# A change to a kernel

A Trainium2 kernel in Tile. Each change is traced through the code before it is run; then its result is given, and at the end why.

## The inputs

From the reference program:

~~~python
D_MODEL = 1024
BATCH = 1
SEQ = 512
DEPTH = 2
CHUNK = 64
Q_BLOCK = 128
N_MIXERS = 2
MEM_LEN = 256
MEM_WIDTH = D_MODEL // 4
MEM_HEADS = 4
MEM_HEAD_DIM = MEM_WIDTH // MEM_HEADS
TOKEN_WIDTH = D_MODEL - MEM_WIDTH
MIX_WIDTH = TOKEN_WIDTH + MEM_WIDTH
DIFF_HEAD_DIM = 64
DIFF_HEADS = TOKEN_WIDTH // (2 * DIFF_HEAD_DIM)
DIFF_PROJ = 3 * TOKEN_WIDTH + MEM_WIDTH
GLA_HEADS = 4
GLA_V_DIM = TOKEN_WIDTH // GLA_HEADS
GLA_K_DIM = GLA_V_DIM // 2
GLA_GATE_RANK = 16
GLA_GATE_TAU = 16.0
GLA_PROJ = 2 * GLA_HEADS * GLA_K_DIM + 2 * TOKEN_WIDTH + GLA_GATE_RANK + MEM_WIDTH
REL_BUCKETS = 32
REL_MAX_DIST = 128
D_FF = ((8 * D_MODEL // 3 + 127) // 128) * 128
CONV_WIDTH = 3
EPS = 1e-6
N_DIFF_LAYERS = (DEPTH + N_MIXERS - 1) // N_MIXERS
N_GLA_LAYERS = DEPTH // N_MIXERS
kernel_name = 'hybrid_diffattn_gla_memxattn_convffn'
_drawn_inputs = setup_inputs
def setup_inputs(seed: int = 0) -> dict:
    key = jax.random.key(seed)
    ks = jax.random.split(key, 21)
    f32 = jnp.float32
    def nrm(k, shape, scale):
        return jax.random.normal(k, shape, f32) * scale
    def gain(k, shape):
        return 1.0 + 0.05 * jax.random.normal(k, shape, f32)
    return {
        'x': nrm(ks[0], (BATCH, SEQ, D_MODEL), 1.0),
        'mem': nrm(ks[1], (BATCH, MEM_LEN, D_MODEL), 1.0),
        'rel_bias': nrm(ks[2], (REL_BUCKETS, DIFF_HEADS), 0.5),
        'attn_norm': gain(ks[3], (DEPTH, D_MODEL)),
        'ffn_norm': gain(ks[4], (DEPTH, D_MODEL)),
        'mem_norm': gain(ks[5], (DEPTH, D_MODEL)),
        'w_in_diff': nrm(ks[6], (N_DIFF_LAYERS, D_MODEL, DIFF_PROJ), D_MODEL ** -0.5),
        'diff_qk_norm': gain(ks[7], (N_DIFF_LAYERS, 2, DIFF_HEAD_DIM)),
        'diff_lambda': nrm(ks[8], (N_DIFF_LAYERS, 4, DIFF_HEAD_DIM), 0.1),
        'diff_out_norm': gain(ks[9], (N_DIFF_LAYERS, 2 * DIFF_HEAD_DIM)),
        'w_in_gla': nrm(ks[10], (N_GLA_LAYERS, D_MODEL, GLA_PROJ), D_MODEL ** -0.5),
        'gla_gate_w': nrm(ks[11], (N_GLA_LAYERS, GLA_GATE_RANK, GLA_HEADS * GLA_K_DIM), GLA_GATE_RANK ** -0.5),
        'gla_gate_b': nrm(ks[12], (N_GLA_LAYERS, GLA_HEADS * GLA_K_DIM), 0.1),
        'gla_out_norm': gain(ks[13], (N_GLA_LAYERS, GLA_V_DIM)),
        'w_mem_kv': nrm(ks[14], (DEPTH, D_MODEL, 2 * MEM_WIDTH), D_MODEL ** -0.5),
        'mem_qk_norm': gain(ks[15], (DEPTH, 2, MEM_HEAD_DIM)),
        'w_out': nrm(ks[16], (DEPTH, MIX_WIDTH, D_MODEL), MIX_WIDTH ** -0.5),
        'w_up': nrm(ks[17], (DEPTH, D_MODEL, 2 * D_FF), D_MODEL ** -0.5),
        'conv_w': nrm(ks[18], (DEPTH, CONV_WIDTH, 2 * D_FF), CONV_WIDTH ** -0.5),
        'conv_b': nrm(ks[19], (DEPTH, 2 * D_FF), 0.02),
        'w_down': nrm(ks[20], (DEPTH, D_FF, D_MODEL), D_FF ** -0.5),
    }
def setup_inputs(seed=0):
    import zlib
    import numpy as np
    out = dict(_drawn_inputs(seed))
    spreads = {}
    factors = {'mem_norm': 8.0,
     'gla_gate_b': 3.493,
     'gla_out_norm': 12.316,
     'mem_qk_norm': 8.0,
     'conv_b': 2.956}
    for name, (base, spread) in spreads.items():
        noise = np.random.default_rng([zlib.crc32(name.encode()), seed]).standard_normal(out[name].shape)
        drawn = base * np.exp(spread * noise) if base else spread * noise
        out[name] = __import__('jax').numpy.asarray(drawn.astype(out[name].dtype))
    for name, factor in factors.items():
        out[name] = (out[name] * factor).astype(out[name].dtype)
    return out
~~~

## The kernel

This version passes the check below.

~~~python
import math
from collections import deque
from contextlib import ExitStack
import concourse.bass as bass
import concourse.tile as tile
from concourse import mybir
from concourse._compat import with_exitstack
F32 = mybir.dt.float32
F32R = mybir.dt.float32r
I32 = mybir.dt.int32
AF = mybir.ActivationFunctionType
ALU = mybir.AluOpType
AX = mybir.AxisListType
PSUM = bass.MemoryType.PSUM
DRAM = bass.MemoryType.DRAM
D = 1024
S = 512
KT = D // 128
NB = S // 128
MEM = 256
DFF = 2816
NJ = 2 * DFF // 128
EPS = 1e-6
LAM_INIT = 0.8 - 0.6 * math.exp(-0.3 * 0)
WTILE = 1024
HALVES = (6, 5)
XS = 40
WB = 5
class Filler:
    def __init__(self):
        self.q = deque()
        self.credit = 0.0
    def add(self, cost, fn):
        self.q.append((cost, fn))
    def mark(self, name):
        self.q.append((0.0, name))
    def _pop(self):
        cost, fn = self.q.popleft()
        if isinstance(fn, str):
            return fn
        fn()
        self.credit -= cost
        return None
    def fill(self, us):
        self.credit = min(self.credit, 0.0) + us
        while self.q and (self.credit > 0 or isinstance(self.q[0][1], str)):
            self._pop()
    def need(self, name):
        if any(fn == name for _, fn in self.q):
            while self._pop() != name:
                pass
    def flush(self):
        while self.q:
            self._pop()
        self.credit = 0.0
@with_exitstack
def trunk(ctx, tc, x, mem, rel_bias, attn_norm, ffn_norm, mem_norm, w_in_diff, diff_qk_norm,
          diff_lambda, diff_out_norm, w_in_gla, gla_gate_w, gla_gate_b, gla_out_norm, w_mem_kv,
          mem_qk_norm, w_out, w_up, conv_w, conv_b, w_down, consts, onehot, out):
    nc = tc.nc
    mm = nc.tensor.matmul
    V, A, G = nc.vector, nc.scalar, nc.gpsimd
    perm = ctx.enter_context(tc.tile_pool(name="perm", bufs=1))
    xs = ctx.enter_context(tc.tile_pool(name="xs", bufs=1))
    wp = ctx.enter_context(tc.tile_pool(name="wp", bufs=2))
    cp = ctx.enter_context(tc.tile_pool(name="cp", bufs=4))
    ps = ctx.enter_context(tc.tile_pool(name="ps", bufs=2, space=PSUM))
    dr = ctx.enter_context(tc.tile_pool(name="dr", bufs=1, space=DRAM))
    ctx.enter_context(tc.manual_schedule(engines={mybir.EngineType.PE}))
    def bank(tag):
        return ps.tile([128, 512], F32, name=f"ps_{tag}", tag=tag)
    def xtile():
        return xs.tile([128, S], F32, name="xt", tag="xs", bufs=XS)
    def split_tiles(pool=None, tag="xs", bufs=XS):
        pool = pool or xs
        return (pool.tile([128, S], F32R, name=tag + "h", tag=tag, bufs=bufs),
                pool.tile([128, S], F32R, name=tag + "l", tag=tag, bufs=bufs))
    def small(name, bufs=None):
        return cp.tile([128, 16], F32, name=name, tag=name, bufs=bufs)
    def blk(b, w=128):
        return slice(w * b, w * b + w)
    C = perm.tile([128, 768], F32, name="C")
    ident, U, BEU = C[:, 0:128], C[:, 128:256], C[:, 256:384]
    MP, MF = C[:, 384:512].bitcast(I32), C[:, 512:640].bitcast(I32)
    ones = C[:, 640:768]
    A.dma_start(C, consts)
    eps = perm.tile([128, 1], F32, name="eps")
    V.memset(eps, EPS)
    def transpose(dst, src):
        n = src.shape[0]
        nc.tensor.transpose(dst, src, ident[:n, :n])
    def tables(name):
        tc.keep_in_program_order(A.preload_act_table_set(name))
    def newton(v, y, t):
        V.tensor_mul(t, y, y)
        V.scalar_tensor_tensor(t, t, -0.5, v, op0=ALU.mult, op1=ALU.mult)
        V.scalar_tensor_tensor(y, t, 1.5, y, op0=ALU.add, op1=ALU.mult)
    def rsqrt(src, n, inv, on_dve=False, y=None):
        v, t = small("rs_v")[:, :n], small("rs_t")[:, :n]
        y = small("rs_y")[:, :n] if y is None else y
        V.tensor_scalar(v, src, inv, EPS, op0=ALU.mult, op1=ALU.add)
        if on_dve:
            V.tensor_scalar(t.bitcast(I32), v.bitcast(I32), 1, None, op0=ALU.logical_shift_right)
            V.tensor_scalar(y.bitcast(I32), t.bitcast(I32), -1.0, 1597463007.0, op0=ALU.mult, op1=ALU.add)
            newton(v, y, t)
            newton(v, y, t)
        else:
            A.activation(y, src, AF.Ln, scale=inv, bias=eps)
            A.activation(y, y, AF.Exp, scale=-0.5)
        newton(v, y, t)
        return y
    plan, made = [], []
    K8 = tuple(range(KT))
    PASS = ((0, 1, 2, 6, 7), (3, 4, 5))
    def piece(key, src, ks, *ranges):
        plan.append((key, src, ks, ranges))
    for l in range(2):
        piece(("kv", l), w_mem_kv[l], K8, (0, 512))
    for l in range(2):
        if l == 0:
            w = w_in_diff[0]
            piece(("qk", 0), w, K8, (0, 256), (768, 1024))
            piece(("vm", 0), w, K8, (1536, 1792), (2304, 2560))
            piece(("qk", 1), w, K8, (256, 512), (1024, 1280))
            piece(("v", 1), w, K8, (1792, 2304))
            piece(("qk", 2), w, K8, (512, 768), (1280, 1536))
        else:
            w = w_in_gla[0]
            piece(("gm", 1), w, K8, (2304, 2576))
            for c in range(5):
                piece(("g", c), w, K8, (512 * c, min(512 * c + 512, 2304)))
        for i, ks in enumerate(PASS):
            for c in range(4):
                piece(("o", l, i, c), w_out[l], ks, (256 * c, 256 * c + 256))
        base = 0
        for nq in HALVES:
            for q in range(base, base + nq):
                piece(("ua", l, q), w_up[l], K8, (256 * q, 256 * q + 256))
                piece(("ug", l, q), w_up[l], K8, (DFF + 256 * q, DFF + 256 * q + 256))
            for c in range(4):
                piece(("dn", l, base, c), w_down[l], tuple(range(2 * base, 2 * base + 2 * nq)),
                      (256 * c, 256 * c + 256))
            base += nq
    def make_piece():
        key, src, ks, ranges = plan[len(made)]
        src = src.rearrange("(k p) n -> p k n", p=128)
        w = sum(b - a for a, b in ranges)
        step = WTILE // w
        parts = []
        for i in range(0, len(ks), step):
            kk = ks[i:i + step]
            n = len(kk)
            raw, = (wp.tile([128, WTILE], F32, name="raw", tag="raw", bufs=3)[:, :n * w].rearrange(
                "p (k n) -> p k n", k=n),)
            hi, lo = (wp.tile([128, WTILE], F32R, name=t, tag=t, bufs=WB)[:, :n * w].rearrange(
                "p (k n) -> p k n", k=n) for t in ("whi", "wlo"))
            at = 0
            for c0, c1 in ranges:
                j = 0
                while j < n:
                    e = j + 1
                    while e < n and kk[e] == kk[e - 1] + 1:
                        e += 1
                    nc.sync.dma_start(raw[:, j:e, at:at + c1 - c0], src[:, kk[j]:kk[j] + e - j, c0:c1])
                    j = e
                at += c1 - c0
            A.copy(hi, raw)
            V.tensor_sub(lo, raw, hi.bitcast(F32))
            parts += [(hi[:, j], lo[:, j]) for j in range(n)]
        made.append(parts)
    used = [0]
    def weights(key):
        i = used[0]
        assert plan[i][0] == key, (plan[i][0], key)
        while len(made) < min(i + 2, len(plan)):
            make_piece()
        used[0] += 1
        parts, made[i] = made[i], None
        return parts
    def split(hi, lo, src, gain):
        A.activation(hi, src, AF.Copy, scale=gain)
        V.scalar_tensor_tensor(lo, src, gain, hi.bitcast(F32), op0=ALU.mult, op1=ALU.subtract)
    F = Filler()
    def gemm(sh, sl, nb, key, w, evac, hook=None):
        got, open_ = [], {}
        def unit(b, k0, k1):
            if not got:
                got.extend(weights(key))
            if k0 == 0:
                open_[b] = bank("mm")[:, :w]
            p = open_[b]
            for k in range(k0, k1):
                hi, lo = got[k]
                mm(p, sh[k][:, blk(b)], hi, start=k == 0, stop=False)
                mm(p, sh[k][:, blk(b)], lo, start=False, stop=False)
                mm(p, sl[k][:, blk(b)], hi, start=False, stop=k == KT - 1)
            if k1 == KT:
                if hook is not None and b == 0:
                    hook()
                evac(b, open_.pop(b))
        for b in range(nb):
            for k in range(0, KT, 2):
                F.add(6 * w / 2370.0, lambda b=b, k=k: unit(b, k, k + 2))
    def product(p, parts, n, pairs, ids=None):
        for i in range(len(parts)) if ids is None else ids:
            (hi, lo), (bh, bl) = parts[i], pairs[i]
            mm(p, hi[:, blk(n)], bh, start=i == 0, stop=False)
            mm(p, hi[:, blk(n)], bl, start=False, stop=False)
            mm(p, lo[:, blk(n)], bh, start=False, stop=i == len(parts) - 1)
    xT = [None] * KT
    xh, xl = [None] * KT, [None] * KT
    xres = dr.tile([KT, 128, S], F32, name="xres")
    bias_d = dr.tile([6, 128, 640], F32, name="bias_d")
    cols_a = perm.tile([128, 32], F32, name="cols_a")
    cols = perm.tile([128, 32], F32, name="cols")
    cv = [perm.tile([128, 4, NJ], F32, name=f"cv{l}") for l in range(2)]
    gw = perm.tile([17, 384], F32, name="gw")
    nlam = perm.tile([128, 1], F32, name="nlam")
    kmT = [perm.tile([128, 2, MEM], F32, name=f"kmT{l}") for l in range(2)]
    vm = [perm.tile([128, 2, MEM], F32, name=f"vm{l}") for l in range(2)]
    r_x = perm.tile([128, 3, 4], F32, name="r_x")
    r_mem = perm.tile([128, 2], F32, name="r_mem")
    def col(i, t=cols):
        return t[:, i:i + 1]
    c_attn = lambda l, k: col(8 * l + k, cols_a)
    c_mem = lambda l, k: col(16 + 8 * l + k, cols_a)
    c_ffn = lambda l, k: col(8 * l + k)
    c_dq, c_dk = col(16), col(17)
    c_mq = lambda l: col(18 + 2 * l)
    c_mk = lambda l: col(19 + 2 * l)
    c_do = col(22)
    c_go = lambda t: col(23 + t)
    def group_norm(pool, y, nb, ng, d, on_dve=False):
        ss = small("ss")
        for b in range(0, nb, 2):
            sq = xtile()[:, :2 * ng * d]
            A.activation(sq, y[:, b:b + 2].rearrange("p b n -> p (b n)"), AF.Square)
            V.reduce_sum(ss[:, b * ng:(b + 2) * ng], sq.rearrange("p (g d) -> p g d", d=d), axis=AX.X)
        r = rsqrt(ss[:, :nb * ng], nb * ng, 1.0 / d, on_dve)
        yv = y.rearrange("p b (g d) -> p (b g) d", d=d)
        V.tensor_mul(yv, yv, r.unsqueeze(2).to_broadcast([128, nb * ng, d]))
    tables("natural_log_exp_and_others")
    with tc.tile_pool(name="ini", bufs=1) as ip:
        rows_a = ip.tile([32, 128], F32, name="rows_a")
        rows = ip.tile([26, 128], F32, name="rows")
        mt = ip.tile([128, 2, D], F32, name="mt")
        xt = ip.tile([128, NB, D], F32, name="xt_in")
        for b in range(2):
            nc.sync.dma_start(mt[:, b], mem[0, blk(b)])
        A.dma_start(rows_a[16:32], mem_norm.rearrange("l (k p) -> (l k) p", p=128))
        A.dma_start(rows_a[0:16], attn_norm.rearrange("l (k p) -> (l k) p", p=128))
        make_piece()
        for b in range(NB):
            nc.sync.dma_start(xt[:, b], x[0, blk(b)])
        make_piece()
        G.dma_start(rows[0:16], ffn_norm.rearrange("l (k p) -> (l k) p", p=128))
        for c in range(2):
            G.dma_start(rows[16:18, blk(c, 64)], diff_qk_norm[0])
            G.dma_start(rows[18:22, blk(c, 64)], mem_qk_norm.rearrange("l j d -> (l j) d"))
        G.dma_start(rows[22:23], diff_out_norm)
        G.dma_start(rows[23:24], gla_out_norm[:, 0:128])
        G.dma_start(rows[24:25, 0:64], gla_out_norm[:, 128:192])
        G.dma_start(rows[24:25, 64:128], gla_out_norm[:, 0:64])
        G.dma_start(rows[25:26], gla_out_norm[:, 64:192])
        G.dma_start(gw[0:16], gla_gate_w[0])
        G.dma_start(gw[16:17], gla_gate_b)
        memT = ip.tile([128, KT, MEM], F32, name="memT")
        junk = ip.tile([128, D], F32, name="junk")
        p = bank("lg")
        transpose(p[:, :32], rows_a)
        V.tensor_copy(cols_a, p[:, :32])
        def mem_operands(l, src):
            hs, ls = [], []
            for k in range(KT):
                if k % 2 == 0:
                    mh, ml = split_tiles()
                c = blk(k % 2, 256)
                hs.append(mh[:, c])
                ls.append(ml[:, c])
                split(hs[k], ls[k], src(k), c_mem(l, k))
            return hs, ls
        pm = []
        def mem_features(k):
            if k % 2 == 0:
                p = bank(("tp", "lg", "sm")[k // 2 % 3])
                for j in range(2):
                    for b in range(2):
                        transpose(p[:, 256 * j + 128 * b:256 * j + 128 * b + 128], mt[:, b, blk(k + j)])
                pm.append(p)
            return pm[k // 2][:, blk(k % 2, 256)]
        m0 = mem_operands(0, mem_features)
        for i in range(4):
            A.copy(memT[:, 2 * i:2 * i + 2].rearrange("p a b -> p (a b)"), pm[i])
        ssm = small("ss")
        for b in range(2):
            A.activation(junk, mt[:, b], AF.Square, accum_out=ssm[:, b:b + 1])
        rsqrt(ssm[:, :2], 2, 1.0 / D, y=r_mem)
        def mem_kv(l, ops):
            km = xtile().rearrange("p (b n) -> p b n", b=2)
            def ev(b, p):
                A.activation(km[:, b], p[:, :256], AF.Copy, scale=r_mem[:, b:b + 1])
                A.activation(vm[l][:, b], p[:, 256:], AF.Copy, scale=r_mem[:, b:b + 1])
            def keys():
                p = bank("lg")
                for hp in range(2):
                    for b in range(2):
                        transpose(p[:, 256 * hp + 128 * b:256 * hp + 128 * b + 128], km[:, b, blk(hp)])
                A.activation(kmT[l].rearrange("p a b -> p (a b)"), p, AF.Copy, scale=c_mk(l))
            gemm(*ops, 2, ("kv", l), 512, ev)
            F.add(0.0, lambda: group_norm(None, km, 2, 4, 64))
            return keys
        keys = [mem_kv(0, m0)]
        F.fill(5.0)
        ssx = small("ss")
        for k in range(KT):
            p = bank("tp")
            for b in range(NB):
                transpose(p[:, blk(b)], xt[:, b, blk(k)])
            xh[k], xl[k] = split_tiles()
            split(xh[k], xl[k], p, c_attn(0, k))
            xT[k] = xtile()
            A.copy(xT[k], p)
            G.dma_start(xres[k], xT[k])
            if k == 1:
                keys.append(mem_kv(1, mem_operands(1, lambda k: memT[:, k])))
            F.fill(1.9)
        for b in range(NB):
            A.activation(junk, xt[:, b], AF.Square, accum_out=ssx[:, b:b + 1])
        rsqrt(ssx[:, :NB], NB, 1.0 / D, y=r_x[:, 0])
        p = bank("lg")
        transpose(p[:, :26], rows)
        V.tensor_copy(cols[:, :26], p[:, :26])
        for c in (c_dq, c_mq(0), c_mq(1)):
            V.tensor_scalar_mul(c, c, 0.125)
        V.tensor_scalar_mul(c_do, c_do, 1.0 - LAM_INIT)
        for t in range(3):
            V.tensor_scalar_mul(c_go(t), c_go(t), 0.5)
        F.flush()
    def bias_and_lambda(pool):
        rb = xtile()[:32, :6]
        lv, lp = xtile()[:, :256], xtile()[:, :128].rearrange("p (a b) -> p a b", a=2)
        l2 = small("l2")[:, :2]
        nc.sync.dma_start(rb, rel_bias)
        parts = []
        for c in (slice(0, 512), slice(512, 640)):
            n = c.stop - c.start
            oh = xtile()[:32, :n]
            nc.sync.dma_start(oh, onehot[:, c])
            parts.append((c, n, oh))
        nc.sync.dma_start(lv, diff_lambda[0].rearrange("a b -> (a b)").partition_broadcast(128))
        def run():
            for c, n, oh in parts:
                p = bank("lg")
                mm(p[:6, :n], rb, oh, start=True, stop=True)
                bs = xtile()[:6, :n]
                V.tensor_copy(bs, p[:6, :n])
                nc.sync.dma_start(bias_d[:, :, c], bs.unsqueeze(1).to_broadcast([6, 128, n]))
            lv4 = lv.rearrange("p (a c b) -> p a c b", a=2, c=2)
            V.tensor_mul(lp, lv4[:, :, 0], lv4[:, :, 1])
            V.reduce_sum(l2, lp, axis=AX.X)
            A.activation(l2, l2, AF.Exp)
            V.scalar_tensor_tensor(nlam, l2[:, 1:2], -LAM_INIT, l2[:, 0:1], op0=ALU.add, op1=ALU.subtract)
        return run
    def conv_rows(pool, l):
        cw = conv_w[l].rearrange("t (j p) -> (t j) p", p=128)
        cr = [pool.tile([88, 128], F32, name="cr", bufs=4) for _ in range(2)]
        nc.sync.dma_start(cr[0], cw[0:88])
        nc.sync.dma_start(cr[1][0:44], cw[88:132])
        nc.sync.dma_start(cr[1][44:88], conv_b[l].rearrange("(j p) -> j p", p=128))
        return cr
    def conv_columns(cr, l):
        p = bank("tp")
        for q in range(2):
            transpose(p[:, blk(q, 88)], cr[q])
        V.tensor_copy(cv[l].rearrange("p a b -> p (a b)"), p[:, :176])
    class MemAttn:
        def __init__(self, pool, l, qm, mix, on_dve):
            self.pool, self.l, self.qm, self.mix, self.on_dve = pool, l, qm, mix, on_dve
            self.live = {}
        def norm(self):
            group_norm(self.pool, self.qm, NB, 4, 64, self.on_dve)
        def queries(self):
            self.qT = [xtile() for _ in range(2)]
            for hp in range(2):
                p = bank("tp")
                for b in range(NB):
                    transpose(p[:, blk(b)], self.qm[:, b, blk(hp)])
                A.activation(self.qT[hp], p, AF.Copy, scale=c_mq(self.l))
        def logits(self, u):
            b, j = divmod(u, 2)
            if j == 0:
                self.sm = small("smm")
            pl = bank("lg")
            hh = blk(j, 64)
            for hp in range(2):
                mm(pl[:, blk(hp, 256)], self.qT[hp][hh, blk(b)], kmT[self.l][hh, hp], start=True, stop=True)
            nm = small("nmm")
            V.tensor_reduce(nm[:, :2], pl.rearrange("p (a b) -> p a b", a=2), axis=AX.X, op=ALU.max, negate=True)
            pe = xtile()
            for hp in range(2):
                A.activation(pe[:, blk(hp, 256)], pl[:, blk(hp, 256)], AF.Exp, bias=nm[:, hp:hp + 1],
                             accum_out=self.sm[:, 2 * hp + j:2 * hp + j + 1])
            self.live[u] = pe, self.sm
        def turn(self, u):
            pe, sm = self.live[u]
            pt = bank("tp")
            for t in range(4):
                transpose(pt[:, blk(t)], pe[:, blk(t)])
            pT = xtile()
            V.tensor_copy(pT, pt)
            self.live[u] = pT, sm
        def values(self, u):
            b, j = divmod(u, 2)
            pT, sm = self.live.pop(u)
            if j == 0:
                self.po = bank("sm")
            po = self.po
            for hp in range(2):
                h = 2 * hp + j
                for kb in range(2):
                    mm(po[:, blk(h, 64)], pT[:, blk(2 * hp + kb)], vm[self.l][:, kb, blk(h, 64)],
                       start=kb == 0, stop=kb == 1)
            if j:
                rc = small("rcm")
                V.reciprocal(rc[:, :4], sm[:, :4])
                V.tensor_mul(self.qm[:, b].rearrange("p (h d) -> p h d", d=64),
                             po[:, :256].rearrange("p (h d) -> p h d", d=64),
                             rc[:, :4].unsqueeze(2).to_broadcast([128, 4, 64]))
        def finish(self):
            for hp in range(2):
                p = bank("tp")
                for b in range(NB):
                    transpose(p[:, blk(b)], self.qm[:, b, blk(hp)])
                mh, ml = split_tiles()
                split(mh, ml, p, 1.0)
                self.mix[6 + hp] = (mh, ml)
        def slot(self, t):
            if 0 <= t - 2 < 8:
                self.values(t - 2)
            if 0 <= t < 8:
                self.logits(t)
            if 0 <= t - 1 < 8:
                self.turn(t - 1)
            if t == 11:
                self.finish()
    def diff_layer(pool, mix):
        r = r_x[:, 0]
        qm = pool.tile([128, NB, MEM], F32, name="qm", bufs=1)
        v0 = pool.tile([128, NB, 256], F32, name="v0", bufs=1)
        v12 = pool.tile([128, NB, 512], F32, name="v12", bufs=1)
        vs = [v0, v12[:, :, 0:256], v12[:, :, 256:512]]
        qk = {}
        def halves(d0, d1):
            def ev(b, p):
                A.activation(d0[:, b], p[:, :256], AF.Copy, scale=r[:, b:b + 1])
                A.activation(d1[:, b], p[:, 256:], AF.Copy, scale=r[:, b:b + 1])
            return ev
        def project_qk(pr):
            qk[pr] = (pool.tile([128, NB, 256], F32, name="qs", bufs=1),
                      pool.tile([128, NB, 256], F32, name="ks", bufs=1))
            gemm(xh, xl, NB, ("qk", pr), 512, halves(*qk[pr]))
            F.mark(f"qk{pr}")
        heads = {}
        def norms(pr):
            F.need(f"qk{pr}")
            for t in qk[pr]:
                group_norm(pool, t, NB, 4, 64)
        def prepare(h):
            pr, j = divmod(h, 2)
            t2 = []
            for src, g, nm in zip(qk[pr], (c_dq, c_dk), ("qT", "kT")):
                dst = pool.tile([128, S], F32, name=nm, bufs=3)
                p = bank("tp")
                for b in range(NB):
                    transpose(p[:, blk(b)], src[:, b, blk(j)])
                A.activation(dst, p, AF.Copy, scale=g)
                t2.append(dst)
            sm = cp.tile([128, 16], F32, name="smd", tag="smd")
            heads[h] = dict(q=t2[0], k=t2[1], s2=sm.rearrange("p (m b) -> p m b", b=8),
                            nm=small("nmd"), rc=small("rcd"), v=vs[pr], j=j)
        live = {}
        def logits(u):
            h, i = divmod(u, 4)
            H = heads[h]
            nk = 128 * (i + 1)
            s2, nm, rc = H["s2"], H["nm"], H["rc"]
            if i == 0:
                bt = H["bt"] = pool.tile([128, S], F32, name="bt", bufs=2)
                src = bass.AP(tensor=bias_d.tensor, offset=bias_d[h].offset + 127, ap=[[639, 128], [1, 512]])
                nc.sync.dma_start(bt, src)
                G.memset(bt[0:64, 448:512], -1e30)
            e = []
            for m in range(2):
                hh = blk(m, 64)
                pl = bank("lg")
                mm(pl[:, :nk], H["q"][hh, blk(i)], H["k"][hh, :nk], start=True, stop=True)
                em = xtile()
                n1 = nm[:, 2 * i + m:2 * i + m + 1]
                V.tensor_tensor_reduce(
                    out=em[:, :nk], in0=pl[:, :nk], in1=H["bt"][:, 384 - 128 * i:512], scale=-1.0,
                    scalar=1e38, op0=ALU.add, op1=ALU.min, accum_out=n1)
                A.activation(em[:, :nk], em[:, :nk], AF.Exp, scale=-1.0, bias=n1,
                             accum_out=s2[:, m, i:i + 1])
                e.append(em)
            V.reciprocal(rc[:, 2 * i:2 * i + 1], s2[:, 1, i:i + 1])
            V.tensor_scalar(rc[:, 2 * i + 1:2 * i + 2], rc[:, 2 * i:2 * i + 1],
                            s2[:, 0, i:i + 1], nlam, op0=ALU.mult, op1=ALU.mult)
            V.scalar_tensor_tensor(e[1][:, :nk], e[1][:, :nk], rc[:, 2 * i + 1:2 * i + 2],
                                   e[0][:, :nk], op0=ALU.mult, op1=ALU.add)
            live[u] = e[1]
        def turn(u):
            i = u % 4
            nk = 128 * (i + 1)
            pt = bank("tp")
            for kb in range(i + 1):
                transpose(pt[:, blk(kb)], live[u][:, blk(kb)])
            wT = xtile()
            A.copy(wT[:, :nk], pt[:, :nk])
            live[u] = wT
        def values(u):
            h, i = divmod(u, 4)
            H = heads[h]
            if i == 0:
                F.need(f"v{h // 2}")
                H["po"] = bank("sm")
            po, wT = H["po"], live.pop(u)
            for kb in range(i + 1):
                mm(po[:, blk(i)], wT[:, blk(kb)], H["v"][:, kb, blk(H["j"])], start=kb == 0, stop=kb == i)
            if i == 3:
                rs = small("rs0")
                V.reciprocal(rs[:, :NB], H["s2"][:, 0, :NB])
                o = H["o"] = pool.tile([128, NB, 128], F32, name="o", bufs=2)
                V.tensor_mul(o, po.rearrange("p (b d) -> p b d", d=128),
                             rs[:, :NB].unsqueeze(2).to_broadcast([128, NB, 128]))
                group_norm(pool, o, NB, 1, 128)
        def finish(h):
            p = bank("tp")
            for b in range(NB):
                transpose(p[:, blk(b)], heads[h]["o"][:, b])
            mh, ml = split_tiles()
            split(mh, ml, p, c_do)
            mix[h] = (mh, ml)
        run = bias_and_lambda(pool)
        project_qk(0)
        gemm(xh, xl, NB, ("vm", 0), 512, halves(v0, qm))
        F.fill(4.0)
        for f in keys:
            f()
            F.fill(2.0)
        norms(0)
        run()
        F.flush()
        ma = MemAttn(pool, 0, qm, mix, False)
        ma.norm()
        prepare(0)
        prepare(1)
        M0 = 6
        for t in range(28):
            if t == 0:
                project_qk(1)
                gemm(xh, xl, NB, ("v", 1), 512, lambda b, p: A.activation(
                    v12[:, b], p, AF.Copy, scale=r[:, b:b + 1]))
                F.mark("v1")
            if t == 8:
                project_qk(2)
            if t in (6, 14):
                norms(t // 8 + 1)
            if t == 8:
                crs = [conv_rows(pool, l) for l in range(2)]
            if t in (15, 16):
                conv_columns(crs[t - 15], t - 15)
            if t == 18:
                load_x()
                out_proj(0, mix, 0, None)
            f = 2.1 if t < 16 else 1.3
            if t in (7, 15):
                prepare(t // 4 + 1)
                prepare(t // 4 + 2)
            if t == 2:
                ma.queries()
            if t < 24:
                logits(t)
            if 0 <= t - 2 < 24:
                values(t - 2)
            F.fill(f)
            if 0 <= t - 1 < 24:
                turn(t - 1)
            ma.slot(t - M0)
            F.fill(f)
            if t % 4 == 3 and t >= 7:
                finish(t // 4 - 1)
        F.flush()
    def gla_layer(pool, mix, acc):
        r = r_x[:, 2]
        qm = pool.tile([128, NB, MEM], F32, name="qm", bufs=1)
        q = pool.tile([128, NB, 384], F32, name="q", bufs=1)
        k = pool.tile([128, NB, 384], F32, name="k", bufs=1)
        v = pool.tile([128, NB, 768], F32, name="gv", bufs=1)
        rr = pool.tile([128, NB, 768], F32, name="rr", bufs=1)
        la = pool.tile([128, NB, 384], F32, name="la", bufs=1)
        gl = pool.tile([128, NB, 16], F32, name="gl", bufs=1)
        glT = xtile()[:17]
        rq, rh = small("rq"), small("rh")
        def scales():
            token_rsqrt(acc, 2, True)
            V.tensor_scalar_mul(rq[:, :NB], r, 96.0 ** -0.5)
            V.tensor_scalar_mul(rh[:, :NB], r, 0.5)
        def copy(dst, src, b, sc=r):
            A.activation(dst, src, AF.Copy, scale=sc[:, b:b + 1])
        def ev_gl(b, p):
            copy(gl[:, b], p[:, :16], b)
            copy(qm[:, b], p[:, 16:], b)
        def ev_r(b, p, off, w):
            th = xtile()[:, :w]
            d = rr[:, b, off:off + w]
            A.activation(th, p, AF.Tanh, scale=rh[:, b:b + 1])
            copy(d, p, b)
            V.scalar_tensor_tensor(d, th, 1.0, d, op0=ALU.add, op1=ALU.mult)
        def ev0(b, p):
            copy(q[:, b], p[:, :384], b, rq)
            copy(k[:, b, :128], p[:, 384:], b)
        def ev1(b, p):
            copy(k[:, b, 128:], p[:, :256], b)
            copy(v[:, b, :256], p[:, 256:], b)
        gemm(xh, xl, NB, ("gm", 1), 272, ev_gl, scales)
        F.flush()
        gemm(xh, xl, NB, ("g", 0), 512, ev0)
        gemm(xh, xl, NB, ("g", 1), 512, ev1)
        F.mark("qk")
        gemm(xh, xl, NB, ("g", 2), 512, lambda b, p: copy(v[:, b, 256:], p, b))
        F.mark("v")
        gemm(xh, xl, NB, ("g", 3), 512, lambda b, p: ev_r(b, p, 0, 512))
        F.mark("r0")
        gemm(xh, xl, NB, ("g", 4), 256, lambda b, p: ev_r(b, p, 512, 256))
        F.mark("r1")
        ma = MemAttn(pool, 1, qm, mix, True)
        G.memset(glT, 1.0)
        F.fill(1.0)
        p = bank("tp")
        for b in range(NB):
            transpose(p[:16, blk(b)], gl[:, b])
        V.tensor_copy(glT[:16], p[:16])
        ma.norm()
        F.fill(2.0)
        for b in range(NB):
            pz = bank("lg")
            mm(pz[:, :384], glT[:, blk(b)], gw, start=True, stop=True)
            t = xtile()[:, :384]
            A.activation(t, pz[:, :384], AF.Abs)
            A.activation(t, t, AF.Exp, scale=-1.0)
            A.activation(t, t, AF.Ln, bias=1.0)
            V.scalar_tensor_tensor(la[:, b], pz[:, :384], 0.0, t, op0=ALU.min, op1=ALU.subtract)
            F.fill(1.5)
        tables("exp_and_others")
        ma.queries()
        F.fill(2.0)
        for t in range(12):
            ma.slot(t)
            F.fill(2.0)
        two = [[xtile()[:96] for _ in range(2)] for _ in range(2)]
        ie, ed, qi, ke, ki = (xtile()[:96] for _ in range(5))
        s = xtile()
        kd, o_ = {}, {}
        def decays(h):
            eg = two[0][h % 2]
            hs = blk(h, 96)
            pg, pd = bank("lg"), bank("lg")
            for b in range(NB):
                mm(pg[:96, blk(b)], la[:, b, hs], U, start=True, stop=True)
                mm(pd[:96, blk(b)], la[:, b, hs], BEU, start=True, stop=True)
            A.activation(eg, pg[:96], AF.Exp, scale=1.0 / 16)
            A.activation(ie, pg[:96], AF.Exp, scale=-1.0 / 16)
            A.activation(ed, pd[:96], AF.Exp, scale=1.0 / 16)
        def products(h):
            eg, qe = two[0][h % 2], two[1][h % 2]
            hs = blk(h, 96)
            pq, pk = bank("tp"), bank("tp")
            for b in range(NB):
                transpose(pq[:96, blk(b)], q[:, b, hs])
            for b in range(NB):
                transpose(pk[:96, blk(b)], k[:, b, hs])
            V.tensor_mul(qe, pq[:96], eg)
            V.tensor_mul(ki, pk[:96], ie)
            V.tensor_mul(qi, pq[:96], ie)
            V.tensor_mul(ke, pk[:96], eg)
            V.tensor_mul(ed, pk[:96], ed)
        def scores(h):
            qe = two[1][h % 2]
            G.memset(s, 0.0)
            sv = s.rearrange("p (b n) -> p b n", b=NB)
            for a_, b_, M in ((ki, qe, MP), (ke, qi, MF)):
                pp = bank("lg")
                for b in range(NB):
                    mm(pp[:, blk(b)], a_[:, blk(b)], b_[:, blk(b)], start=True, stop=True)
                V.copy_predicated(sv, M.unsqueeze(1).to_broadcast([128, NB, 128]),
                                  pp.rearrange("p (b n) -> p b n", b=NB))
        def turn_keys(h):
            pt = bank("tp")
            for b in range(NB):
                transpose(pt[:, blk(b, 96)], ed[:, blk(b)])
            kd[h] = pool.tile([128, NB, 96], F32, name="kd", bufs=1)
            A.copy(kd[h].rearrange("p b d -> p (b d)"), pt[:, :384])
        state = {}
        def states(h, b2):
            eg = two[0][h % 2]
            if h:
                F.need("v")
            pkv = bank("lg"), bank("lg")
            for c in range(2):
                for b in (2 * b2, 2 * b2 + 1):
                    if 2 * b + c < 7:
                        mm(pkv[c][:96, blk(b % 2, 192)], kd[h][blk(c, 64), b], v[blk(c, 64), b, blk(h, 192)],
                           start=True, stop=True)
            for n in range(4 * b2, min(4 * b2 + 4, 7)):
                b, c = divmod(n, 2)
                sl = pkv[c][:96, blk(b % 2, 192)]
                sn = pool.tile([96, 192], F32, name="st", bufs=4)
                if n == 0:
                    V.tensor_copy(sn, sl)
                else:
                    V.scalar_tensor_tensor(sn, state[n - 1], eg[:, 64 * n + 63:64 * n + 64], sl,
                                           op0=ALU.mult, op1=ALU.add)
                state[n] = sn
        def outputs(h, b2):
            qe = two[1][h % 2]
            hv = blk(h, 192)
            if b2 == 0:
                o_[h] = pool.tile([128, NB, 192], F32, name="go", bufs=1)
            po = bank("sm")
            for b in (2 * b2, 2 * b2 + 1):
                oc = blk(b % 2, 192)
                if b:
                    mm(po[:, oc], s[:, blk(b)], v[:, b, hv], start=True, stop=False)
                else:
                    for c in range(2):
                        mm(po[blk(c, 64), oc], s[:, blk(c, 64)], v[:, b, hv], start=True, stop=c == 0)
                for c in range(2):
                    n = 2 * b + c
                    if n:
                        mm(po[blk(c, 64), oc], qe[:, blk(n, 64)], state[n - 1], start=False, stop=True)
            A.copy(o_[h][:, 2 * b2:2 * b2 + 2].rearrange("p b d -> p (b d)"), po[:, :384])
        def gate(h):
            F.need(f"r{h // 2}")
            group_norm(pool, o_[h], NB, 1, 192, True)
            V.tensor_mul(rr[:, :, blk(h, 192)], rr[:, :, blk(h, 192)], o_[h])
        def finish(pair):
            for t in range(3 * pair, 3 * pair + 3):
                p = bank("tp")
                for b in range(NB):
                    transpose(p[:, blk(b)], rr[:, b, blk(t)])
                mh, ml = split_tiles()
                split(mh, ml, p, c_go(t % 3))
                mix[t] = (mh, ml)
        f = 2.0
        decays(0)
        F.need("qk")
        F.fill(f)
        products(0)
        F.fill(f)
        for h in range(4):
            scores(h)
            F.fill(f)
            turn_keys(h)
            if h < 3:
                decays(h + 1)
            F.fill(f)
            states(h, 0)
            F.fill(f)
            outputs(h, 0)
            states(h, 1)
            if h < 3:
                products(h + 1)
            F.fill(f)
            outputs(h, 1)
            gate(h)
            F.fill(f)
            if h == 2:
                finish(0)
                F.need("r1")
                load_x()
                out_proj(1, mix, 0, None)
        F.fill(22.0)
        finish(1)
        F.flush()
    def load_x():
        for k in range(KT):
            xT[k] = xtile()
            nc.sync.dma_start(xT[k], xres[k])
    def update(n, p, gain, acc):
        V.tensor_add(xT[n], xT[n], p)
        if gain is None:
            return
        xh[n], xl[n] = split_tiles()
        split(xh[n], xl[n], xT[n], gain(n))
        sq = xtile()
        A.activation(sq, xT[n], AF.Square)
        if acc[0] is not None:
            (V if n == KT - 1 else G).tensor_add(sq, sq, acc[0])
        acc[0] = sq
    def token_rsqrt(acc, i, on_dve):
        p = bank("sm")
        for b in range(NB):
            mm(p[:, b:b + 1], acc[0][:, blk(b)], ones[:, 0:1], start=True, stop=True)
        return rsqrt(p[:, :NB], NB, 1.0 / D, on_dve, y=r_x[:, i])
    def out_proj(l, mix, part, acc):
        ks = PASS[part]
        got = {}
        def unit(c, n, i):
            if i == 0:
                if n == 0:
                    got[c] = weights(("o", l, part, c))
                got["p"] = bank("mm")
            p = got["p"]
            product(p, got[c], n, [mix[k] for k in ks], (i,))
            if i == len(ks) - 1:
                update(2 * c + n, p, None if acc is None else (lambda k: c_ffn(l, k)), acc)
        for c in range(4):
            for n in range(2):
                for i in range(len(ks)):
                    F.add(0.65, lambda c=c, n=n, i=i: unit(c, n, i))
    def ffn(pool, l, acc):
        rB = pool.tile([128, S], F32, name="rB", bufs=1)
        us = [pool.tile([128, S + 2], F32, name=f"u{i}", bufs=1) for i in range(4)]
        for u in us:
            G.memset(u[:, 0:2], 0.0)
        nu = [0]
        def up(parts, n):
            i = nu[0]
            nu[0] += 1
            p = bank("mm" if i % 4 < 2 else "sm")
            product(p, parts, n, list(zip(xh, xl)))
            return p, us[i % 4]
        def conv(p, u, j):
            V.tensor_mul(u[:, 2:], p, rB)
            c = pool.tile([128, S], F32, name="cvo", bufs=6)
            A.activation(c, u[:, 2:], AF.Identity, scale=cv[l][:, 2, j:j + 1], bias=cv[l][:, 3, j:j + 1])
            V.scalar_tensor_tensor(c, u[:, 1:S + 1], cv[l][:, 1, j:j + 1], c, op0=ALU.mult, op1=ALU.add)
            V.scalar_tensor_tensor(c, u[:, 0:S], cv[l][:, 0, j:j + 1], c, op0=ALU.mult, op1=ALU.add)
            return c
        def row_scales(r):
            p = bank("sm")
            for b in range(NB):
                dg = pool.tile([128, 128], F32, name="dg", bufs=2)
                V.tensor_scalar_mul(dg, ident, r[:, b:b + 1])
                mm(p[:, blk(b)], ones, dg, start=True, stop=True)
            A.copy(rB, p)
        base = 0
        for half, nq in enumerate(HALVES):
            mids = []
            for q in range(base, base + nq):
                wa = weights(("ua", l, q))
                wg = None
                for n in range(2):
                    ua = up(wa, n)
                    wg = wg or weights(("ug", l, q))
                    if q == 0 and n == 0:
                        r = token_rsqrt(acc, 1, False)
                    ug = up(wg, n)
                    if q == 0 and n == 0:
                        row_scales(r)
                    ca = conv(*ua, 2 * q + n)
                    cg = conv(*ug, 22 + 2 * q + n)
                    A.activation(cg, cg, AF.Silu)
                    V.tensor_mul(ca, ca, cg)
                    mh, ml = split_tiles() if len(mids) < 7 else split_tiles(pool, "mid", 14)
                    A.copy(mh, ca)
                    V.tensor_sub(ml, ca, mh.bitcast(F32))
                    mids.append((mh, ml))
            last = half == 1
            if last and l == 0:
                tables("natural_log_exp_and_others")
            acc2 = [None]
            todo = []
            def to_out(c):
                for n in range(2):
                    ot = xtile()
                    p = bank("mm" if n == 0 else "sm")
                    for b in range(NB):
                        transpose(p[:, blk(b)], xT[2 * c + n][:, blk(b)])
                    if n:
                        A.copy(ot, p)
                    else:
                        V.tensor_copy(ot, p)
                    nc.sync.dma_start(out[0, :, blk(2 * c + n)].rearrange("(b p) n -> p b n", p=128),
                                      ot.rearrange("p (b n) -> p b n", b=NB))
            for c in range(4):
                pn = bank("lg"), bank("tp")
                parts = weights(("dn", l, base, c))
                for n in range(2):
                    product(pn[n], parts, n, mids)
                    if n == 0 and todo:
                        to_out(todo.pop())
                for n in range(2):
                    update(2 * c + n, pn[n], (lambda k: c_attn(1, k)) if last and l == 0 else None, acc2)
                    if last and l == 0:
                        nc.sync.dma_start(xres[2 * c + n], xT[2 * c + n])
                if last and l == 1:
                    todo.append(c)
            if todo:
                to_out(todo.pop())
            base += nq
        return acc2
    acc = None
    for l in range(2):
        with tc.tile_pool(name=f"at{l}", bufs=2) as pool:
            mix = [None] * 8
            if l == 0:
                diff_layer(pool, mix)
            else:
                gla_layer(pool, mix, acc)
            acc = [None]
            out_proj(l, mix, 1, acc)
            F.flush()
        with tc.tile_pool(name=f"ff{l}", bufs=2) as pool:
            acc = ffn(pool, l, acc)
_INS = ["x", "mem", "rel_bias", "attn_norm", "ffn_norm", "mem_norm", "w_in_diff", "diff_qk_norm",
        "diff_lambda", "diff_out_norm", "w_in_gla", "gla_gate_w", "gla_gate_b", "gla_out_norm",
        "w_mem_kv", "mem_qk_norm", "w_out", "w_up", "conv_w", "conv_b", "w_down"]
def _constants():
    import numpy as np
    i = np.arange(128)
    same = (i[:, None] // 64) == (i[None, :] // 64)
    le = i[:, None] <= i[None, :]
    c = np.zeros((128, 768), np.float32)
    c[:, 0:128] = np.eye(128)
    c[:, 128:256] = same & le
    c[:, 256:384] = same & ~le
    c[:, 384:512] = same & le
    c[:, 512:640] = same & ~le
    c[:, 640:768] = 1.0
    rel = np.arange(640) - 511
    n = np.abs(rel)
    large = 8 + sum((n >= t).astype(np.int64) for t in (12, 16, 23, 32, 46, 64, 91))
    bucket = np.where(n < 8, n, large) + np.where(rel > 0, 16, 0)
    onehot = (np.arange(32)[:, None] == bucket[None, :]).astype(np.float32)
    return c, onehot
def kernel(**inputs):
    import numpy as np
    import concourse.bacc as _bacc
    import concourse.tile as _tile
    from concourse.bass_utils import run_bass_kernel_spmd as _run
    nc = _bacc.Bacc("TRN2", target_bir_lowering=False, num_devices=1)
    arrays, args = {}, []
    c, onehot = _constants()
    named = [(n, inputs[n]) for n in _INS] + [("consts", c), ("onehot", onehot)]
    for name, a in named:
        a = np.ascontiguousarray(a)
        arrays[f"in_{name}_dram"] = a
        args.append(nc.dram_tensor(f"in_{name}_dram", a.shape, mybir.dt.from_np(a.dtype),
                                   kind="ExternalInput").ap())
    args.append(nc.dram_tensor("out_0_dram", (1, S, D), F32, kind="ExternalOutput").ap())
    with _tile.TileContext(nc) as tc:
        trunk(tc, *args)
    r = _run(nc, [arrays], core_ids=[0])
    return r.results[0]["out_0_dram"]
~~~

## The check

Each version is built for the chip and then run in the instruction-level simulator with its race detector on. The run must end, and the outputs must be finite and agree with the reference within bounds. A version can fail by a data race, a semaphore race, a deadlock, NaN or inf, wrong values, a read of memory that it has not written, or a refusal by the build. The simulator fills memory that was never written with NaN and refuses most reads of bytes that still belong to an earlier tile. Tile gives a tile its slot at its first write; tiles of one tag take their slots in the order in which the code first writes them, while other ready work may be reordered; a deadlock over slots is found when the kernel is built.

## Change 1, to the kernel above

~~~diff
--- before.py
+++ after.py
@@ -111,7 +111,7 @@
         return y
     plan, made = [], []
     K8 = tuple(range(KT))
-    PASS = ((0, 1, 2, 6, 7), (3, 4, 5))
+    PASS = ((0, 1), (2, 3, 6, 7), (4, 5)), ((0, 1, 2, 6, 7), (3, 4, 5))
     def piece(key, src, ks, *ranges):
         plan.append((key, src, ks, ranges))
     for l in range(2):
@@ -129,7 +129,7 @@
             piece(("gm", 1), w, K8, (2304, 2576))
             for c in range(5):
                 piece(("g", c), w, K8, (512 * c, min(512 * c + 512, 2304)))
-        for i, ks in enumerate(PASS):
+        for i, ks in enumerate(PASS[l]):
             for c in range(4):
                 piece(("o", l, i, c), w_out[l], ks, (256 * c, 256 * c + 256))
         base = 0
@@ -245,10 +245,10 @@
         rows = ip.tile([26, 128], F32, name="rows")
         mt = ip.tile([128, 2, D], F32, name="mt")
         xt = ip.tile([128, NB, D], F32, name="xt_in")
+        nc.sync.dma_start(rows_a[16:32], mem_norm.rearrange("l (k p) -> (l k) p", p=128))
+        nc.sync.dma_start(rows_a[0:16], attn_norm.rearrange("l (k p) -> (l k) p", p=128))
         for b in range(2):
             nc.sync.dma_start(mt[:, b], mem[0, blk(b)])
-        A.dma_start(rows_a[16:32], mem_norm.rearrange("l (k p) -> (l k) p", p=128))
-        A.dma_start(rows_a[0:16], attn_norm.rearrange("l (k p) -> (l k) p", p=128))
         make_piece()
         for b in range(NB):
             nc.sync.dma_start(xt[:, b], x[0, blk(b)])
@@ -569,9 +569,11 @@
                 crs = [conv_rows(pool, l) for l in range(2)]
             if t in (15, 16):
                 conv_columns(crs[t - 15], t - 15)
-            if t == 18:
+            if t == 14:
                 load_x()
                 out_proj(0, mix, 0, None)
+            if t == 20:
+                out_proj(0, mix, 1, None)
             f = 2.1 if t < 16 else 1.3
             if t in (7, 15):
                 prepare(t // 4 + 1)
@@ -656,7 +658,7 @@
         F.fill(2.0)
         for t in range(12):
             ma.slot(t)
-            F.fill(2.0)
+            F.fill(2.4)
         two = [[xtile()[:96] for _ in range(2)] for _ in range(2)]
         ie, ed, qi, ke, ki = (xtile()[:96] for _ in range(5))
         s = xtile()
@@ -725,7 +727,7 @@
             qe = two[1][h % 2]
             hv = blk(h, 192)
             if b2 == 0:
-                o_[h] = pool.tile([128, NB, 192], F32, name="go", bufs=1)
+                o_[h] = pool.tile([128, NB, 192], F32, name="go", bufs=2)
             po = bank("sm")
             for b in (2 * b2, 2 * b2 + 1):
                 oc = blk(b % 2, 192)
@@ -739,10 +741,10 @@
                     if n:
                         mm(po[blk(c, 64), oc], qe[:, blk(n, 64)], state[n - 1], start=False, stop=True)
             A.copy(o_[h][:, 2 * b2:2 * b2 + 2].rearrange("p b d -> p (b d)"), po[:, :384])
-        def gate(h):
-            F.need(f"r{h // 2}")
-            group_norm(pool, o_[h], NB, 1, 192, True)
-            V.tensor_mul(rr[:, :, blk(h, 192)], rr[:, :, blk(h, 192)], o_[h])
+        def gate(pair):
+            F.need(f"r{pair}")
+            for h in (2 * pair, 2 * pair + 1):
+                V.tensor_mul(rr[:, :, blk(h, 192)], rr[:, :, blk(h, 192)], o_[h])
         def finish(pair):
             for t in range(3 * pair, 3 * pair + 3):
                 p = bank("tp")
@@ -751,7 +753,7 @@
                 mh, ml = split_tiles()
                 split(mh, ml, p, c_go(t % 3))
                 mix[t] = (mh, ml)
-        f = 2.0
+        f = 2.5
         decays(0)
         F.need("qk")
         F.fill(f)
@@ -772,13 +774,15 @@
                 products(h + 1)
             F.fill(f)
             outputs(h, 1)
-            gate(h)
+            group_norm(pool, o_[h], NB, 1, 192, True)
             F.fill(f)
             if h == 2:
+                gate(0)
+                F.fill(2.6)
                 finish(0)
-                F.need("r1")
                 load_x()
                 out_proj(1, mix, 0, None)
+        gate(1)
         F.fill(22.0)
         finish(1)
         F.flush()
@@ -803,7 +807,7 @@
             mm(p[:, b:b + 1], acc[0][:, blk(b)], ones[:, 0:1], start=True, stop=True)
         return rsqrt(p[:, :NB], NB, 1.0 / D, on_dve, y=r_x[:, i])
     def out_proj(l, mix, part, acc):
-        ks = PASS[part]
+        ks = PASS[l][part]
         got = {}
         def unit(c, n, i):
             if i == 0:
@@ -909,7 +913,7 @@
             else:
                 gla_layer(pool, mix, acc)
             acc = [None]
-            out_proj(l, mix, 1, acc)
+            out_proj(l, mix, len(PASS[l]) - 1, acc)
             F.flush()
         with tc.tile_pool(name=f"ff{l}", bufs=2) as pool:
             acc = ffn(pool, l, acc)
~~~

### Trace

1. Hunks in order.
- `PASS` is per layer: layer 0 `(0,1),(2,3,6,7),(4,5)`; layer 1 unchanged. `piece` loop and `ks` index `PASS[l]`; final `out_proj` takes `len(PASS[l])-1`. Touches `plan`, tags `raw`, `whi`, `wlo`.
- The `rows_a` DMAs move from `A` to `nc.sync`, ahead of `mt`.
- `load_x` and part 0 move from t=18 to t=14; part 1 is queued at t=20. Touches `mix`, `xT`, tag `xs` (40 slots), bank `mm`.
- Fill credits 2.0→2.4, `f` 2.0→2.5, new `F.fill(2.6)`.
- `go` gets `bufs=2`; `gate` works per pair; `group_norm` stays per head; `F.need("r1")` leaves h==2; `gate(1)` follows the loop.

2. `rows_a`. Plain fp32 loads on SP are legal; Tile orders them before `transpose(p[:, :32], rows_a)`. Both halves are written. Closed.

3. Plan order, layer 0. Plan: qk2, o(0,0,0..3), o(0,1,·), o(0,2,·), ua. The filler is FIFO: qk2 queued at t=8, part 0 at 14, part 1 at 20, part 2 after the layer. The `assert plan[i][0] == key` holds.

4. Is `mix[k]` set when a unit runs? `product(p, got[c], n, [mix[k] for k in ks], (i,))` unpacks only `pairs[i]`. `finish(t // 4 - 1)` at the end of t=7,11,15,19,23,27 gives heads 0..5. `ma.slot(t - 6)` finishes at t=17, giving mix 6,7. Part 0 needs 0,1 (t=11) by t=14. Part 1 needs 2 (15), 3 (end of 19), 6,7 (17) by t=20. Part 2 runs after t=27. All are present. `start=i == 0`, `stop` on the last part fit lengths 2, 4, 2. Each k is summed once, and only part 2 receives `acc`.

5. Weight slots, `WB = 5`. With w=256, step = 4, so each layer-0 o piece is now one tile (before: two for the five-k pass). A 512-wide piece is four tiles. Fetching qk2 makes o(0,0,0): 4+1 = 5 tiles, which fit. For ks (2,3,6,7) the run loop issues `src[:, 2:4]` into `raw[:, 0:2]` and `src[:, 6:8]` into `raw[:, 2:4]`, filling all four.

6. `load_x` at t=14 reads `xres`, written in the opening by `G.dma_start(xres[k], xT[k])` and not rewritten until the FFN. Tile tracks that pool tile.

7. Does tag `xs` overflow at t=14? `xh`,`xl` (16 tiles) live until the last qk2 matmul. Is that before t=14? A unit costs 6·512/2370 = 1.296; qk2 is 16 units = 20.7; t=8..13 give 6·4.2 = 25.2. Also `norms(2)` at t=14 calls `F.need("qk2")` before `load_x` in code. So the 16 are released by then. Live at t=14: xT 8, mix 4, `ma.qT` up to 2, em/wT about 4, pe/pT about 3, sq 2: about 23. At t=27: at most 8 + 16 mix + transients, about 30, as in the passing code. The peak earlier, t≤13, is unchanged. No overflow. The eight SP loads wait only on work written before them.

8. Bank `mm`, 2 slots: out_proj units open one group at a time, and the attention stages use `lg`, `tp`, `sm`, so an open group spanning fills blocks nobody.

9. Layer 1 filler timeline. Queue after the `gm` flush: g0..g3 at 20.7 each, g4 at 16·0.648 = 10.4; marks qk 41.5, v 62.2, r0 82.9, r1 93.3. Credits before `decays(0)`: 1+2+6+2+28.8 = 39.8 (positive credit is spent while the queue has work). `need("qk")` runs to 41.5, then `fill` recomputes `min(credit,0)+us`, so the forced work is debt: the total after two fills is about 44.8–46. In h=0: after scores 47.3, after turn_keys 49.8, then `states(0, 0)`.

10. `states` has `if h: F.need("v")`, so h=0 does not force g2. Head 0 reads `v[..., blk(0,192)]`, columns 0:192, written by `ev1` into `v[:, b, :256]` under mark qk. Covered. h=1 forces v; the `need` line closes it.

11. Is `rr` ready for `gate`? Mark r0 covers columns 0:512, heads 0,1 need 0:384: `gate(0)` has `need("r0")`. Heads 2,3 need 384:768: `gate(1)` has `need("r1")`. If the mark was already popped, the work is done. `ev_r` writes never follow a gate on the same columns. The removed `F.need("r1")` ordered g4 before the o pieces; FIFO order still does. Five fills per head give 44.8+12.5·3 = 82.3 at the end of h=2, so g4 is still queued there.

12. Does `go` with 2 slots suffice? Lifetimes now: `o_[0]` is written in `outputs(0,0)`, `o_[1]` in `outputs(1,0)`. Their last reader is `V.tensor_mul(rr..., o_[h])` in `gate(0)`, called under `if h == 2:` at the end of iteration 2. But `outputs(2, 0)` runs earlier in iteration 2, allocates `o_[2]` of tag `go`, and first writes it with `A.copy(o_[h][:, 0:2]..., po[:, :384])`. Three tiles are alive in code order against two slots. The copy waits for release of `o_[0]`, which needs gate(0)'s multiply, written later.

13. Can Tile hoist that multiply? Only PE is under `manual_schedule`; V and A work may be reordered when ready. The multiply needs normalised `o_[0]` (ready in h=0) and all `rr` writes of columns 0:192 from g3, blocks b=0..3. So the question is where g3's matmuls stand in PE order. At `outputs(2,0)` credit is 44.8+25+7.5 = 77.3; g3 spans 62.2–82.9, so about 12 of 16 units are issued: b=0..2, with b=3 later.

14. What on PE stands between? `outputs(2,0)` holds one `sm` bank whose copy is stuck. `states(2,1)` uses `lg`; its V work needs no `go`. `products(3)` uses `tp`, writing `two[1][1]`, ki, qi, ke, ed, whose readers are earlier PE work. Fill to 79.8 (at most about 81.1 with overshoot): 14–15 units. `outputs(2,1)` takes the second `sm` slot, free since `outputs(1,1)`'s copy completed; its matmuls run and its copy stalls. The next fill and `need("r0")` issue the last g3 units on `mm`, evacuated by A and V operations independent of `o_[2]`. With reordering, `ev_r` b=3 completes, gate(0)'s multiplies run, and `o_[0]`, `o_[1]` release. The next `sm` use is `outputs(3,0)`, later on PE than g3's end, so no PE cycle forms.

15. Other tags in that cycle? `ev_r` first writes `th = xtile()`, tag `xs`. Between the stuck copy and the last `ev_r`, code writes `group_norm(pool, o_[2], ...)`, whose `sq = xtile()` is first written by `A.activation(sq, y[:, b:b + 2]..., AF.Square)`, reading `o_[2]`. Tiles of one tag are first written in code order. After the pre-`outputs(2,1)` fill, credit 79.8 gives (79.8−62.2)/1.296 = 13.6, so 14 units, at most 15; unit 16, carrying `evac(3)`, comes after `group_norm`. Its `th` therefore waits behind `sq`.

16. The cycle: `o_[2]` write waits for a `go` slot; the slot waits on gate(0)'s multiply, which reads `rr[:, :, 0:192]` including b=3; `V.scalar_tensor_tensor(d, th, ...)` for b=3 needs `th`; `th` follows `sq`; `sq` reads `o_[2]`. Nothing breaks it.

17. Remaining places: `o_[3]` needs only the slot freed by gate(0). The extra `go` slot adds 3072 bytes per partition; the total is not formed here, so this trace does not rule out a space refusal.

18. Weighing. Layer 0 changes close. The slot cycle of step 16 does not depend on timing, only on the filler count, which has one unit of margin. A space refusal ranks below it. The build is expected to report a deadlock over `go` slots.

Verdict before the run: it deadlocks (chance of passing: 12 in 100).

### Result

The version deadlocked.

~~~text
DeadlockException: Deadlock detected!
Tile go_6546 (needed by I-6554, InstTensorCopy from kernel.py::743) is waiting for a slot of tag 'go' (without tag= or offset=, a tile's tag is its name) of pool 'at1' (bufs=2); all of that tag's slots are held by go_6176, go_6359.
Tile whi_6877 (needed by I-6880, InstTensorCopy from kernel.py::167) is waiting for a slot of tag 'whi' (without tag= or offset=, a tile's tag is its name) of pool 'wp' (bufs=5); all of that tag's slots are held by whi_6321, whi_6327, whi_6644, whi_6651, whi_6870.
Tile raw_6996 (needed by I-6999, InstDMACopy from kernel.py::164) is waiting for a slot of tag 'raw' (without tag= or offset=, a tile's tag is its name) of pool 'wp' (bufs=3); all of that tag's slots are held by raw_6876, raw_6949, raw_6956.
If the tiles on a line above must be live at the same time, raise bufs= for their tag or give some of them another tag.
  line 956, in kernel: with _tile.TileContext(nc) as tc:
~~~

## Trying a fix

Steps 12 to 16 found it: `go_6546` is `o_[2]`, and the holders `go_6176` and `go_6359` are `o_[0]` and `o_[1]`. The `whi` and `raw` waits are likely downstream. The repair must put `gate(0)` before the first write of `o_[2]`, without a third slot.

~~~diff
--- before.py
+++ after.py
@@ -769,4 +769,6 @@
             states(h, 0)
             F.fill(f)
+            if h == 2:
+                gate(0)
             outputs(h, 0)
             states(h, 1)
@@ -778,5 +780,4 @@
             F.fill(f)
             if h == 2:
-                gate(0)
                 F.fill(2.6)
                 finish(0)
~~~

`gate(0)` now forces g3 out and reads `o_[0]` and `o_[1]` before `o_[2]` is written, so both `go` slots come free, and `o_[3]` finds the second. The risk is tag `xs`: `load_x` beside pending g4 reaches about 41 tiles against 40. The matmuls of `scores(3)`, ahead of the remaining g4 units on PE, free `ki`, `ke` and `qi`, so that wait should end. Space does not grow. A pass is likely. Chance of passing: 84 in 100.

The patched version passed the check.

The run confirms that calling `gate(0)` before `outputs(2, 0)` clears the build and the check; the patched version was not run on a chip. It cures the fault and keeps `bufs=2` and the pairing. It gives up some deferral of g3: `F.need("r0")` forces four units there. The end of iteration 1 also comes before that write; it was not tried. "must" is too strong: a third slot, if it fitted, was another way, untried. The `xs` total of 41 stays an estimate.

## Why change 1 failed

The rule that decides the case is the check's own: tiles of one tag are first written in code order. It lets a wait on a `go` slot pass through `xs` and hold back the multiplies that would free that slot, although other ready V and A work may be reordered.

In the original kernel `gate(h)` followed `outputs(h, 1)` directly, so each `o_[h]` had its last reader before the next was written, and one slot sufficed.

On a chip. The build stops while the instructions are being ordered, so no program exists and nothing reaches a chip.

The trace in hindsight. Steps 12, 15 and 16 hold; the message confirms the cycle only at its `go` end. Step 14's conclusion that `gate(0)`'s multiplies run and `o_[0]`, `o_[1]` release is false: the message shows both slots still held, and steps 15–16 of the trace already overturn it.

Step 18's "one unit of margin" holds: exactly 14 units precede `group_norm` and the evacuation is in unit 16, so a 15th unit would leave the cycle standing and only a 16th would remove that link.

Step 7, "t=8..13 give 6·4.2 = 25.2" against 20.7, omits the backlog: three gemms cost 62.2 against 58.8 of credit for t=0..13. `F.need("qk2")`, also quoted there, closes it.

The patched version keeps `bufs=2` and the layer 0 edits, settling the space doubt of step 17 and steps 2–8 for the check. Step 7's live counts were estimates.

To carry over. When a change moves the last reader of a pooled tile later, or the first write of a later tile of its tag earlier, list each tag's first writes and last reads in code order and count live tiles against `bufs`. If the count exceeds `bufs`, check whether the releasing reader depends on the tile that waits, through data, through the order of a queue or, as here, through another tag's write order.
